# Removal of the staged-dump debugging path from the whole-layer kernel, with a tidied semaphore wait in the layer norm

A Trainium2 kernel in raw Bass, reviewed for correctness before it was run.

## The reference

~~~python
import jax, jax.numpy as jnp
from jax import lax
import numpy as np
D_MODEL = 1024
BATCH = 1
SEQ = 1024
DEPTH = 1
DEC_BATCH = 8
DEC_SEQ = 1
PAST_LEN = 2048
PAGE_SIZE = 128
H_A = 8
HD_A = 64
D_A = H_A * HD_A
D_LORA_W = 64
D_LORA_A = 64
D_LORA_G = 128
GN_EPS = 64e-5
H_Q = 8
H_KV = 2
G_Q = H_Q // H_KV
HD_B = 64
D_B = H_Q * HD_B
WINDOW = 128
ATTN_BLOCK = 128
N_KEYS = 128
N_EXPERTS = N_KEYS * N_KEYS
PEER_HEADS = 8
PEER_DKEY = 256
PEER_HALF = PEER_DKEY // 2
PEER_TOPK = 16
PEER_BLOCK = 128
OFF_R = 0
OFF_K = OFF_R + D_A
OFF_V = OFF_K + D_A
OFF_WD = OFF_V + D_A
OFF_AD = OFF_WD + D_LORA_W
OFF_GD = OFF_AD + D_LORA_A
SHIFT_W = OFF_GD + D_LORA_G
OFF_Q = SHIFT_W
OFF_KB = OFF_Q + D_B
OFF_VB = OFF_KB + H_KV * HD_B
OFF_GA = OFF_VB + H_KV * HD_B
OFF_GB = OFF_GA + D_MODEL
D_IN = OFF_GB + D_MODEL
N_MOD = 6
LN_EPS = 1e-5
DEEPNORM_ALPHA = (2.0 * DEPTH) ** 0.25
DEEPNORM_BETA = (8.0 * DEPTH) ** -0.25
NEG_INF = -1e30
kernel_name = 'rwkv7_swa_sink_peer_deepnorm_step'
def _layernorm(x, g, b, eps=LN_EPS):
    xf = x.astype(jnp.float32)
    mu = jnp.mean(xf, -1, keepdims=True)
    var = jnp.mean(jnp.square(xf - mu), -1, keepdims=True)
    return ((xf - mu) * lax.rsqrt(var + eps) * g + b).astype(x.dtype)
def _alibi_slopes():
    return jnp.asarray(2.0 ** (-8.0 * np.arange(1, H_Q + 1) / H_Q), jnp.float32)
def _sink_attention(q, k, v, rel, valid, sinks):
    s = jnp.einsum('...qkgd,...skd->...kgqs', q, k).astype(jnp.float32) * (HD_B ** -0.5)
    slopes = _alibi_slopes().reshape(H_KV, G_Q, 1, 1)
    s = s - slopes * rel[..., None, None, :, :].astype(jnp.float32)
    s = jnp.where(valid[..., None, None, :, :], s, NEG_INF)
    sink = jnp.broadcast_to(sinks.astype(jnp.float32).reshape(H_KV, G_Q, 1, 1), s.shape[:-1] + (1,))
    p = jax.nn.softmax(jnp.concatenate([s, sink], axis=-1), axis=-1)[..., :-1]
    return jnp.einsum('...kgqs,...skd->...qkgd', p.astype(v.dtype), v)
def _banded_window_attention(q, k, v, sinks):
    n, t = q.shape[:2]
    nb = t // ATTN_BLOCK
    qb = q.reshape(n, nb, ATTN_BLOCK, H_KV, G_Q, HD_B)
    def band(z):
        zp = jnp.concatenate([jnp.zeros_like(z[:, :ATTN_BLOCK]), z], axis=1)
        zp = zp.reshape(n, nb + 1, ATTN_BLOCK, H_KV, HD_B)
        return jnp.concatenate([zp[:, :-1], zp[:, 1:]], axis=2)
    blk = jnp.arange(nb)[:, None, None]
    q_pos = blk * ATTN_BLOCK + jnp.arange(ATTN_BLOCK)[None, :, None]
    k_pos = (blk - 1) * ATTN_BLOCK + jnp.arange(2 * ATTN_BLOCK)[None, None, :]
    rel = q_pos - k_pos
    valid = (k_pos >= 0) & (rel >= 0) & (rel <= WINDOW)
    o = _sink_attention(qb, band(k), band(v), rel, valid, sinks)
    return o.reshape(n, t, H_KV, G_Q, HD_B)
def _buffer_window_attention(q, k, v, k_buf, v_buf, sinks):
    t, wb = q.shape[1], k_buf.shape[1]
    k_all = jnp.concatenate([k_buf, k.astype(k_buf.dtype)], axis=1)
    v_all = jnp.concatenate([v_buf, v.astype(v_buf.dtype)], axis=1)
    q_pos = PAST_LEN + jnp.arange(t)
    k_pos = PAST_LEN - wb + jnp.arange(wb + t)
    rel = q_pos[:, None] - k_pos[None, :]
    valid = (rel >= 0) & (rel <= WINDOW)
    o = _sink_attention(q, k_all, v_all, rel, valid, sinks)
    return o, k_all[:, -wb:], v_all[:, -wb:]
def _rwkv7_scan(r, w, k, v, kk, a, s0):
    def step(S, inp):
        r_t, w_t, k_t, v_t, kk_t, a_t = inp
        sa = jnp.einsum('nhij,nhj->nhi', S, -kk_t)
        S = (S * w_t[:, :, None, :] + sa[..., None] * (kk_t * a_t)[:, :, None, :]
             + v_t[..., None] * k_t[:, :, None, :])
        return S, jnp.einsum('nhij,nhj->nhi', S, r_t)
    xs = tuple(jnp.moveaxis(z, 1, 0) for z in (r, w, k, v, kk, a))
    S, ys = lax.scan(step, s0, xs)
    return jnp.moveaxis(ys, 0, 1), S
def _mixer(h, shift_prev, wkv0, k_buf, v_buf, lp):
    n, t, _ = h.shape
    f32 = jnp.float32
    p = h @ lp['w_in']
    ps = p[..., :SHIFT_W]
    prev = jnp.concatenate([shift_prev[:, None].astype(ps.dtype), ps[:, :-1]], axis=1)
    xs = ps + (prev - ps) * lp['mu_shift']
    heads = lambda z: z.reshape(n, t, H_A, HD_A)
    r = xs[..., OFF_R:OFF_K].astype(f32)
    k = xs[..., OFF_K:OFF_V].astype(f32)
    v = xs[..., OFF_V:OFF_WD].astype(f32)
    wd = xs[..., OFF_WD:OFF_AD]
    ad = xs[..., OFF_AD:OFF_GD]
    gd = xs[..., OFF_GD:SHIFT_W]
    w_log = -jax.nn.softplus(-(lp['rwkv_w0'] + jnp.tanh(wd) @ lp['rwkv_w2']).astype(f32)) - 0.5
    decay = jnp.exp(-jnp.exp(w_log))
    a = jax.nn.sigmoid((lp['rwkv_a0'] + ad @ lp['rwkv_a2']).astype(f32))
    g = jax.nn.sigmoid(gd) @ lp['rwkv_g2']
    kk = heads(k * lp['rwkv_k_k'])
    kk = kk / jnp.maximum(jnp.sqrt(jnp.sum(jnp.square(kk), -1, keepdims=True)), 1e-12)
    k = k * (1.0 + (a - 1.0) * lp['rwkv_k_a'])
    r, k, v, a, decay = heads(r), heads(k), heads(v), heads(a), heads(decay)
    y, wkv_new = _rwkv7_scan(r, decay, k, v, kk, a, wkv0.astype(f32))
    mu = jnp.mean(y, -1, keepdims=True)
    var = jnp.mean(jnp.square(y - mu), -1, keepdims=True)
    y = ((y - mu) * lax.rsqrt(var + GN_EPS)).reshape(n, t, D_A) * lp['rwkv_gn_g'] + lp['rwkv_gn_b']
    bonus = jnp.sum(r * k * lp['rwkv_r_k'], -1, keepdims=True) * v
    y_a = ((y + bonus.reshape(n, t, D_A)).astype(h.dtype) * g) @ lp['w_pa']
    q = p[..., OFF_Q:OFF_KB].reshape(n, t, H_KV, G_Q, HD_B)
    kb = p[..., OFF_KB:OFF_VB].reshape(n, t, H_KV, HD_B)
    vb = p[..., OFF_VB:OFF_GA].reshape(n, t, H_KV, HD_B)
    if k_buf is None:
        ob = _banded_window_attention(q, kb, vb, lp['attn_sinks'])
        k_new, v_new = kb[:, -WINDOW:], vb[:, -WINDOW:]
    else:
        ob, k_new, v_new = _buffer_window_attention(q, kb, vb, k_buf, v_buf, lp['attn_sinks'])
    y_b = ob.reshape(n, t, D_B) @ lp['w_pb']
    merged = jax.nn.sigmoid(p[..., OFF_GA:OFF_GB]) * y_a + jax.nn.sigmoid(p[..., OFF_GB:D_IN]) * y_b
    return merged @ lp['w_o'], ps[:, -1], wkv_new, k_new, v_new
def _peer(h, lp):
    n, t, d = h.shape
    xf = h.reshape(n * t, d)
    m = xf.shape[0]
    xp = jnp.pad(xf, ((0, (-m) % PEER_BLOCK), (0, 0)))
    blocks = xp.reshape(-1, PEER_BLOCK, d)
    def one_block(xb):
        q = (xb @ lp['peer_wq']).astype(jnp.float32).reshape(PEER_BLOCK, PEER_HEADS, 2, PEER_HALF)
        s1 = jnp.einsum('bhd,kd->bhk', q[:, :, 0], lp['peer_sub_keys'][0].astype(jnp.float32))
        s2 = jnp.einsum('bhd,kd->bhk', q[:, :, 1], lp['peer_sub_keys'][1].astype(jnp.float32))
        v1, i1 = lax.top_k(s1, PEER_TOPK)
        v2, i2 = lax.top_k(s2, PEER_TOPK)
        cand = (v1[..., :, None] + v2[..., None, :]).reshape(PEER_BLOCK, PEER_HEADS, PEER_TOPK * PEER_TOPK)
        sc, ci = lax.top_k(cand, PEER_TOPK)
        e1 = jnp.take_along_axis(i1, ci // PEER_TOPK, axis=-1)
        e2 = jnp.take_along_axis(i2, ci % PEER_TOPK, axis=-1)
        idx = (e1 * N_KEYS + e2).reshape(PEER_BLOCK, PEER_HEADS * PEER_TOPK)
        gate = jax.nn.softmax(sc, axis=-1).reshape(PEER_BLOCK, PEER_HEADS * PEER_TOPK)
        u = lp['peer_u'][idx]
        act = jax.nn.gelu(jnp.einsum('bkd,bd->bk', u, xb).astype(jnp.float32), approximate=False)
        return jnp.einsum('bk,bkd->bd', (gate * act).astype(xb.dtype), lp['peer_v'][idx])
    out = lax.map(one_block, blocks)
    return out.reshape(-1, d)[:m].reshape(n, t, d)
def _layer(x, c, shift_prev, wkv0, k_buf, v_buf, lp):
    mod = (jax.nn.silu(c) @ lp['w_ada'] + lp['b_ada'])[:, None, :]
    sh_m, sc_m, gt_m, sh_f, sc_f, gt_f = jnp.split(mod, N_MOD, axis=-1)
    mix, shift_new, wkv_new, k_new, v_new = _mixer(x * (1.0 + sc_m) + sh_m, shift_prev, wkv0, k_buf, v_buf, lp)
    x = _layernorm(DEEPNORM_ALPHA * x + gt_m * mix, lp['ln1_g'], lp['ln1_b'])
    ff = _peer(x * (1.0 + sc_f) + sh_f, lp)
    x = _layernorm(DEEPNORM_ALPHA * x + gt_f * ff, lp['ln2_g'], lp['ln2_b'])
    return x, (shift_new, wkv_new, k_new, v_new)
def setup_inputs(seed: int = 0) -> dict:
    key = jax.random.key(seed)
    ks = iter(jax.random.split(key, 40))
    nrm = lambda shape, scale: scale * jax.random.normal(next(ks), shape, jnp.float32)
    L, D = DEPTH, D_MODEL
    wb = min(WINDOW, PAST_LEN)
    return {
        'x_prompt': nrm((BATCH, SEQ, D), 1.0),
        'x_sample': nrm((DEC_BATCH, DEC_SEQ, D), 1.0),
        'state_wkv': nrm((L, DEC_BATCH, H_A, HD_A, HD_A), 0.1),
        'state_shift': nrm((L, DEC_BATCH, SHIFT_W), 1.0),
        'cache_k_win': nrm((L, DEC_BATCH, wb, H_KV, HD_B), 1.0),
        'cache_v_win': nrm((L, DEC_BATCH, wb, H_KV, HD_B), 1.0),
        'c_prompt': nrm((BATCH, D), 1.0),
        'c_sample': nrm((DEC_BATCH, D), 1.0),
        'ln_in_g': 1.0 + nrm((D,), 0.05),
        'ln_in_b': nrm((D,), 0.02),
        'w_ada': nrm((L, D, N_MOD * D), 0.5 * D ** -0.5),
        'b_ada': nrm((L, N_MOD * D), 0.02),
        'w_in': nrm((L, D, D_IN), D ** -0.5),
        'mu_shift': jax.random.uniform(next(ks), (L, SHIFT_W), jnp.float32),
        'rwkv_w0': jax.random.uniform(next(ks), (L, D_A), jnp.float32, -6.0, -1.0),
        'rwkv_w2': nrm((L, D_LORA_W, D_A), 0.5 * D_LORA_W ** -0.5),
        'rwkv_a0': nrm((L, D_A), 0.5),
        'rwkv_a2': nrm((L, D_LORA_A, D_A), D_LORA_A ** -0.5),
        'rwkv_g2': nrm((L, D_LORA_G, D_A), D_LORA_G ** -0.5),
        'rwkv_k_k': 0.85 + nrm((L, D_A), 0.1),
        'rwkv_k_a': 1.0 + nrm((L, D_A), 0.1),
        'rwkv_r_k': nrm((L, H_A, HD_A), 0.1),
        'rwkv_gn_g': 1.0 + nrm((L, D_A), 0.05),
        'rwkv_gn_b': nrm((L, D_A), 0.02),
        'attn_sinks': nrm((L, H_Q), 1.0),
        'w_pa': nrm((L, D_A, D), DEEPNORM_BETA * D_A ** -0.5),
        'w_pb': nrm((L, D_B, D), DEEPNORM_BETA * D_B ** -0.5),
        'w_o': nrm((L, D, D), DEEPNORM_BETA * D ** -0.5),
        'ln1_g': 1.0 + nrm((L, D), 0.05),
        'ln1_b': nrm((L, D), 0.02),
        'peer_wq': nrm((L, D, PEER_HEADS * PEER_DKEY), D ** -0.5),
        'peer_sub_keys': nrm((L, 2, N_KEYS, PEER_HALF), PEER_HALF ** -0.5),
        'peer_u': nrm((L, N_EXPERTS, D), D ** -0.5),
        'peer_v': nrm((L, N_EXPERTS, D), DEEPNORM_BETA),
        'ln2_g': 1.0 + nrm((L, D), 0.05),
        'ln2_b': nrm((L, D), 0.02),
    }
def reference(x_prompt, x_sample, state_wkv, state_shift, cache_k_win, cache_v_win, c_prompt, c_sample,
              ln_in_g, ln_in_b, w_ada, b_ada, w_in, mu_shift, rwkv_w0, rwkv_w2, rwkv_a0, rwkv_a2, rwkv_g2,
              rwkv_k_k, rwkv_k_a, rwkv_r_k, rwkv_gn_g, rwkv_gn_b, attn_sinks, w_pa, w_pb, w_o, ln1_g, ln1_b,
              peer_wq, peer_sub_keys, peer_u, peer_v, ln2_g, ln2_b):
    xp = _layernorm(x_prompt, ln_in_g, ln_in_b)
    xs = _layernorm(x_sample, ln_in_g, ln_in_b)
    n_p = xp.shape[0]
    st_p, st_s = [], []
    for l in range(DEPTH):
        lp = {
            'w_ada': w_ada[l], 'b_ada': b_ada[l], 'w_in': w_in[l], 'mu_shift': mu_shift[l],
            'rwkv_w0': rwkv_w0[l], 'rwkv_w2': rwkv_w2[l], 'rwkv_a0': rwkv_a0[l], 'rwkv_a2': rwkv_a2[l],
            'rwkv_g2': rwkv_g2[l], 'rwkv_k_k': rwkv_k_k[l], 'rwkv_k_a': rwkv_k_a[l], 'rwkv_r_k': rwkv_r_k[l],
            'rwkv_gn_g': rwkv_gn_g[l], 'rwkv_gn_b': rwkv_gn_b[l], 'attn_sinks': attn_sinks[l],
            'w_pa': w_pa[l], 'w_pb': w_pb[l], 'w_o': w_o[l], 'ln1_g': ln1_g[l], 'ln1_b': ln1_b[l],
            'peer_wq': peer_wq[l], 'peer_sub_keys': peer_sub_keys[l], 'peer_u': peer_u[l],
            'peer_v': peer_v[l], 'ln2_g': ln2_g[l], 'ln2_b': ln2_b[l],
        }
        xp, sp = _layer(xp, c_prompt, jnp.zeros((n_p, SHIFT_W), xp.dtype),
                        jnp.zeros((n_p, H_A, HD_A, HD_A), jnp.float32), None, None, lp)
        xs, ss = _layer(xs, c_sample, state_shift[l], state_wkv[l], cache_k_win[l], cache_v_win[l], lp)
        st_p.append(sp)
        st_s.append(ss)
    stk = lambda sts, i: jnp.stack([s[i] for s in sts])
    return (xp, xs, stk(st_p, 1), stk(st_s, 1), stk(st_p, 0), stk(st_s, 0),
            stk(st_p, 2), stk(st_s, 2), stk(st_p, 3), stk(st_s, 3))
_drawn_inputs = setup_inputs
def setup_inputs(seed=0):
    import zlib
    import numpy as np
    out = dict(_drawn_inputs(seed))
    spreads = {}
    factors = {'rwkv_r_k': 5.447,
     'rwkv_gn_g': 31.842,
     'rwkv_gn_b': 64.0,
     'attn_sinks': 36.732,
     'ln2_b': 2.939,
     'w_pb': 3.047}
    for name, (base, spread) in spreads.items():
        noise = np.random.default_rng([zlib.crc32(name.encode()), seed]).standard_normal(out[name].shape)
        drawn = base * np.exp(spread * noise) if base else spread * noise
        out[name] = __import__('jax').numpy.asarray(drawn.astype(out[name].dtype))
    for name, factor in factors.items():
        out[name] = (out[name] * factor).astype(out[name].dtype)
    return out
~~~

## The kernel before

This version passed the check below.

Parts that the change does not touch are left out, as marked.

~~~python
from contextlib import ExitStack
import concourse.bass as bass
from concourse import mybir
F32 = mybir.dt.float32
F32R = mybir.dt.float32r
U32 = mybir.dt.uint32
ALU = mybir.AluOpType
ACT = mybir.ActivationFunctionType
AX_X = mybir.AxisListType.X
P = 128
D = 1024
KD = D // P
TP = 1024
NS = 8
T = TP + NS
NT = 3
TN = T // NT
HD = 64
NP = 4
NMOD = 48
C = 64
NC = TP // C
DECAY = 0.6065306597126334
ALPHA = 2.0 ** 0.25
LN_EPS = 1e-5
GN_EPS = 64e-5
WIN = 128
NB = TP // WIN
NEG = -1e30
NH = 8
TOPK = 16
NKEY = 128
SCALE = HD ** -0.5
CONST = {}
VEC = {}
# ... lines 36 to 41 left out
LEVELS = (2, 4, 8, 16, 32)
NCONST = _layout(CONST, [("ident", 128), ("ident64", 64), ("headsum", 128), ("mean", 128), ("headmean", 128),
# ... lines 44 to 46 left out
NVEC = _layout(VEC, [("ln_in_g", 8), ("ln_in_b", 8), ("ln1_g", 8), ("ln1_b", 8), ("ln2_g", 8), ("ln2_b", 8),
                     ("b_ada", NMOD), ("mu", 14), ("w0", 4), ("a0", 4), ("k_k", 4), ("k_a", 4), ("r_k", 4),
                     ("gn_g", 4), ("gn_b", 4)])
SH_M, SC_M, GT_M, SH_F, SC_F, GT_F = (8 * i for i in range(6))
def carry(eng, sem):
    eng.sem_inc(sem, 1)
class Chain:
    def __init__(self, eng, sem):
        self.eng, self.sem, self.base, self.n = eng, sem, 0, 0
    def __call__(self, ins):
        self.n += 1
        ins.then_inc(self.sem, 1)
        self.eng.wait_ge(self.sem, self.base + self.n + 1)
    def enter(self, i, per):
        self.start = self.base + self.n
        self.base, self.n, self.per = i * per + self.start, 0, per
    def leave(self, turns):
        assert self.n == self.per, f"links per turn: {self.n}, not {self.per}"
        self.base, self.n = self.start + turns * self.per, 0
def kernel_program(nc, io, dbg):
    with ExitStack() as top:
        def sb(stack, name, shape, dt=F32):
            return stack.enter_context(nc.sbuf_tensor(name, shape, dt))
        def pb(stack, name, shape, dt=F32):
            return stack.enter_context(nc.psum_tensor(name, shape, dt))
        def sm(stack, *names):
            sems = [nc.alloc_semaphore(n) for n in names]
            for s in sems:
                nc.gpsimd.sem_inc(s, 1)
            nc.all_engine_barrier()
            stack.callback(nc.clear_and_free_semaphores, sems)
            return sems
        consts = sb(top, "consts", [P, NCONST])
        vecs = sb(top, "vecs", [P, NVEC])
        mod = sb(top, "mod", [P, NMOD, 1 + NS])
        x = sb(top, "x", [P, KD, T])
        env = dict(nc=nc, io=io, sb=sb, pb=pb, sm=sm, consts=consts, vecs=vecs, mod=mod, x=x, dbg=dbg)
        modulation_and_input(**env)
        with ExitStack() as mix:
            env["h"] = sb(mix, "h", [P, KD, T])
            layernorm(**env, name="in", modulate=(SC_M, SH_M))
            if dbg.get("stop") == 1:
                dump(**env, what={"x": x, "h": env["h"], "mod": mod}); return
            env["ya"] = sb(mix, "ya", [P, NP, T])
            env["ob"] = sb(mix, "ob", [P, NP, T])
            with ExitStack() as rw:
                for n in ("kt", "kh", "bh", "vt"):
                    env[n] = sb(rw, n, [P, NP, T])
                env["sgd"] = sb(rw, "sgd", [P, T])
                env["pc"] = sb(rw, "pc", [P, NP, NC])
                env["ws"] = sb(rw, "ws", [P, NP, NS])
                rwkv_inputs(**env)
                if dbg.get("stop") == 2:
                    dump(**env, what={n: env[n] for n in ("ya", "kt", "kh", "bh", "vt", "ob", "ws", "pc", "sgd")}); return
                rwkv_scan(**env)
                if dbg.get("stop") == 3:
                    dump(**env, what={n: env[n] for n in ("ya",)}); return
                rwkv_samples(**env)
            attention(**env)
            if dbg.get("stop") == 4:
                dump(**env, what={n: env[n] for n in ("ya", "ob")}); return
            env["merged"] = sb(mix, "merged", [P, KD, T])
            merge(**env)
            if dbg.get("stop") == 5:
                dump(**env, what={n: env[n] for n in ("merged",)}); return
            mixer_output(**env)
        with ExitStack() as pr:
            env["hh"] = sb(pr, "hh", [P, KD, T], F32R)
            env["hl"] = sb(pr, "hl", [P, KD, T], F32R)
            with ExitStack() as q:
                env["h"] = sb(q, "h_peer", [P, KD, T])
                layernorm(**env, name="1", modulate=(SC_F, SH_F))
                if dbg.get("stop") == 6:
                    dump(**env, what={n: env[n] for n in ("x", "h")}); return
                split_input(**env)
                peer_queries(**env)
            env["slots"] = sb(pr, "slots", [P, 3, T])
            peer_select(**env)
            if dbg.get("stop") == 7:
                dump(**env, what={"slots": env["slots"]}); return
            peer_gates(**env)
        with ExitStack() as ex:
            acc = sb(ex, "acc", [P, KD, T])
            peer_experts(**env, acc=acc)
            peer_output(**env, acc=acc)
            if dbg.get("stop") == 8:
                dump(**env, what={"acc": acc}); return
        env["h"] = None
        layernorm(**env, name="2")
        store_output(**env)
def col(consts, name):
    at, n = CONST[name]
    return consts[:, at:at + n]
def vec(vecs, name, k=None):
    at, n = VEC[name]
    return vecs[:, at:at + n] if k is None else vecs[:, at + k:at + k + 1]
def dump(nc, io, sm, dbg, what, **_):
    with ExitStack() as ph:
        dumped, = sm(ph, "dumped")
        with nc.Block() as block:
            @block.sync
            def _(sp):
                for n, (name, t) in enumerate(what.items()):
                    d = nc.dram_tensor("dbg_" + name, list(t.shape), F32, kind="ExternalOutput").ap()
                    sp.dma_start(d, t[:]).then_inc(dumped, 16)
                sp.wait_ge(dumped, 16 * len(what) + 1)
def modulation_and_input(nc, io, sb, pb, sm, consts, vecs, mod, x, **_):
    TURNS, SLOTS = 6, 2
    with ExitStack() as ph:
        c = sb(ph, "c", [P, KD, 1 + NS])
        c_sig = sb(ph, "c_sig", [P, KD, 1 + NS])
        slab = sb(ph, "slab", [P, SLOTS, KD, 512])
        row = sb(ph, "row", [1 + NS, SLOTS, 512])
        row_ps = [pb(ph, f"row_ps{s}", [1 + NS, 512]) for s in range(SLOTS)]
        turned_ps = [pb(ph, f"turned_ps{s}", [P, 4, 1 + NS]) for s in range(SLOTS)]
        (c_loaded, small_loaded, x_loaded, slab0_loaded, slab1_loaded, sig_ready, silu_ready, slab_free,
         row_summed, row_free, row_ready, turned, turned_free, chain, carried) = sm(
            ph, "c_loaded", "small_loaded", "x_loaded", "slab0_loaded", "slab1_loaded", "sig_ready", "silu_ready",
            "slab_free", "row_summed", "row_free", "row_ready", "turned", "turned_free", "mod_chain", "mod_carried")
        slab_loaded = (slab0_loaded, slab1_loaded)
        with nc.Block() as block:
            @block.sync
            def _(sp):
                sp.dma_start(c[:], io["c"]).then_inc(c_loaded, 16)
                sp.dma_start(vecs[:], io["vecs"]).then_inc(small_loaded, 16)
                sp.dma_start(consts[:], io["consts"]).then_inc(small_loaded, 16)
                with sp.Fori(0, TURNS) as i:
# ... lines 174 to 189 left out
            def _(dve):
# ... lines 191 to 196 left out
                with dve.Fori(0, TURNS) as i:
                    for s in range(SLOTS):
                        dve.wait_ge(turned, i * SLOTS + s + 2)
                        at = VEC["b_ada"][0]
                        bias = vecs[:, bass.ds(i * (4 * SLOTS) + (4 * s + at), 4)].unsqueeze(2).to_broadcast([P, 4, 1 + NS])
                        nc.vector.tensor_tensor(mod[:, bass.ds(i * (4 * SLOTS) + 4 * s, 4), :], turned_ps[s][:], bias,
                                                ALU.add).then_inc(turned_free, 1)
                dve.wait_ge(turned_free, TURNS * SLOTS + 1)
                for m in (SC_M, SC_F):
                    link(nc.vector.tensor_scalar_add(mod[:, m:m + 8, :], mod[:, m:m + 8, :], 1.0))
            @block.tensor
            def _(pe):
# ... lines 209 to 230 left out
def layernorm(nc, io, sb, pb, sm, consts, vecs, mod, x, h, name, modulate=None, **_):
    g, b = f"ln_{name}_g" if name == "in" else f"ln{name}_g", f"ln_{name}_b" if name == "in" else f"ln{name}_b"
    with ExitStack() as ph:
# ... lines 234 to 236 left out
        var_ps = pb(ph, f"var_ps_{name}", [P, NT, 512])
        mean_summed, mean_ready, centred, squared, var_summed, std_ready, chain = sm(
            ph, *(f"{n}_{name}" for n in ("mean_summed", "mean_ready", "centred", "squared", "var_summed",
                                          "std_ready", "ln_chain")))
        flat = stat[:].rearrange("p t n -> p (t n)")
        with nc.Block() as block:
            @block.tensor
            def _(pe):
# ... lines 245 to 247 left out
                                              start=k == 0, stop=k == KD - 1)
                mm.then_inc(mean_summed, 1)
                for k in range(KD):
                    pe.wait_ge(squared, k + 2)
                    for t in range(NT):
                        mm = nc.tensor.matmul(var_ps[:, t, 0:TN], col(consts, "mean"), square[:, k % 2, t],
                                              start=k == 0, stop=k == KD - 1)
                    mm.then_inc(var_summed, 1)
            @block.scalar
            def _(act):
                act.wait_ge(mean_summed, 2)
                nc.scalar.activation(stat[:], mean_ps[:, :, 0:TN], ACT.Copy).then_inc(mean_ready, 1)
                for k in range(KD):
                    act.wait_ge(centred, k + 2)
                    if k >= 2:
                        act.wait_ge(var_summed, k - 1 + 1)
                    nc.scalar.activation(square[:, k % 2].rearrange("p t n -> p (t n)"), x[:, k], ACT.Square)\
                        .then_inc(squared, 1)
                act.wait_ge(var_summed, KD + 1)
                nc.scalar.activation(stat[:], var_ps[:, :, 0:TN], ACT.Sqrt, bias=col(consts, "ln_eps"))\
                    .then_inc(std_ready, 1)
            @block.vector
            def _(dve):
                link = Chain(dve, chain)
                dve.wait_ge(mean_ready, 2)
                for k in range(KD):
                    nc.vector.tensor_tensor(x[:, k], x[:, k], flat, ALU.subtract).then_inc(centred, 1)
                dve.wait_ge(std_ready, 2)
                link(nc.vector.reciprocal(flat, flat))
                for k in range(KD):
                    link(nc.vector.tensor_tensor(x[:, k], x[:, k], flat, ALU.mult))
                    link(nc.vector.tensor_scalar(x[:, k], x[:, k], vec(vecs, g, k), vec(vecs, b, k), ALU.mult, ALU.add))
                    if modulate:
                        sc, sh = (m + k for m in modulate)
                        nc.vector.tensor_scalar(h[:, k, 0:TP], x[:, k, 0:TP], mod[:, sc, 0:1], mod[:, sh, 0:1],
                                                ALU.mult, ALU.add).then_inc(chain, 1)
                        link.n += 1
                        link(nc.vector.tensor_tensor(h[:, k, TP:T], x[:, k, TP:T], mod[:, sc, 1:], ALU.mult))
                        link(nc.vector.tensor_tensor(h[:, k, TP:T], h[:, k, TP:T], mod[:, sh, 1:], ALU.add))
def rwkv_inputs(nc, io, sb, pb, sm, consts, vecs, mod, x, h, ya, ob, kt, kh, bh, vt, sgd, pc, ws, **_):
    with ExitStack() as ph:
# ... lines 289 to 308 left out
        with nc.Block() as block:
            @block.sync
            def _(sp):
                sp.dma_start(io["x_saved"], x[:]).then_inc(x_saved, 16)
# ... lines 313 to 375 left out
            def _(act):
# ... lines 377 to 383 left out
                act.wait_ge(mixed, 3)
                nc.scalar.activation(sgd[:], sgd[:], ACT.Sigmoid).then_inc(tanh_ready, 1)
                with act.Fori(0, NP) as p:
                    act.wait_ge(turn_done, p + 1)
# ... lines 388 to 392 left out
                    nc.scalar.activation(tiles(sz), ps[1][:, :, 0:TN], ACT.Sigmoid,
                                         bias=vecs[:, bass.ds(p + VEC["w0"][0], 1)]).then_inc(taken, 1)
                    act.wait_ge(summed, p * 7 + 8)
                    act.wait_ge(mixed, p * 3 + 4)
                    nc.scalar.activation(a[:, 1:].rearrange("p (t n) -> p t n", t=NT), ps[0][:, :, 0:TN], ACT.Sigmoid,
                                         bias=vecs[:, bass.ds(p + VEC["a0"][0], 1)]).then_inc(taken, 1)
                    act.wait_ge(summed, p * 7 + 9)
                    act.wait_ge(mixed, p * 3 + 5)
# ... lines 401 to 414 left out
            def _(dve):
                link = Chain(dve, chain)
                V = nc.vector
# ... lines 418 to 435 left out
                with dve.Fori(0, NP) as p:
# ... lines 437 to 447 left out
                    link(V.tensor_scalar(at(kt), at(kh), feature("k_k"), None, ALU.mult))
                    V.tensor_tensor(tmp[:], at(kt), at(kt), ALU.mult).then_inc(sq_ready, 1)
                    dve.wait_ge(taken, p * 6 + 7)
                    link(V.tensor_tensor_scan(decay[:, 1:], reset[:], sz[:], 0.0, ALU.mult, ALU.add))
# ... lines 452 to 469 left out
                    dve.wait_ge(exp_ready, p * 3 + 2)
                    V.tensor_tensor(prompt(ya), prompt(ya), decay[:, 1:1 + TP], ALU.mult).then_inc(chain, 1)
                    link.n += 1
                    V.tensor_copy(ws[:, bass.ds(p, 1), :], decay[:, 1 + TP:1 + T].unsqueeze(1)).then_inc(chain, 1)
                    link.n += 1
                    link(V.tensor_copy(pc[:, bass.ds(p, 1), :], decay[:, 1:1 + TP].rearrange("p (c s) -> p c s", s=C)[:, :, C - 1].unsqueeze(1)))
                    dve.sem_inc(exp_used, 1)
                    dve.wait_ge(exp_ready, p * 3 + 3)
                    V.tensor_tensor(prompt(bh), prompt(bh), decay[:, 1:1 + TP], ALU.mult).then_inc(chain, 1)
                    link.n += 1
                    link(V.tensor_tensor(prompt(kh), prompt(kh), decay[:, 1:1 + TP], ALU.mult))
# ... lines 481 to 489 left out
def rwkv_scan(nc, io, sb, pb, sm, consts, x, ya, kt, kh, bh, vt, pc, **_):
    NL = len(LEVELS)
    with ExitStack() as ph:
        room = x[:].rearrange("p k n -> p (k n)")
        at = [0]
        def rows(*shape):
            n = 1
            for v in shape:
# ... lines 498 to 530 left out
        with nc.Block() as block:
            @block.gpsimd
            def _(pool):
                link = Chain(pool, pool_chain)
                with pool.Fori(0, NC) as c:
                    pool.wait_ge(out_summed, c + 1)
                    G = nc.gpsimd
                    G.tensor_copy(kr[:, :, 0], chunk(kt, c)).then_inc(staged, 1)
                    G.tensor_copy(kr[:, :, 1], chunk(ya, c)).then_inc(staged, 1)
                    G.tensor_copy(bhc, chunk(bh, c)).then_inc(staged, 1)
                    G.tensor_copy(khc, chunk(kh, c)).then_inc(staged, 1)
                    G.tensor_copy(vtc, chunk(vt, c)).then_inc(staged, 1)
                    pool.wait_ge(masked, c * 6 + 7)
                    for n, s in enumerate(LEVELS):
# ... lines 545 to 607 left out
            def _(act):
                with act.Fori(0, NC) as c:
# ... lines 610 to 619 left out
                    act.wait_ge(out_summed, c + 2)
                    nc.scalar.activation(chunk(ya, c), seq_ps[:, 0], ACT.Copy).then_inc(y_ready, 1)
            @block.vector
            def _(dve):
                link = Chain(dve, chain)
                V = nc.vector
# ... lines 626 to 659 left out
def rwkv_samples(nc, io, sb, pb, sm, consts, vecs, x, ya, ob, kt, kh, bh, vt, sgd, ws, **_):
    with ExitStack() as ph:
# ... lines 662 to 672 left out
        with nc.Block() as block:
# ... lines 674 to 680 left out
            def _(pe):
                for n, (src, out) in enumerate(((part, sum_ps), (part2, spread_ps), (part, sum_ps))):
                    pe.wait_ge(part_ready, n + 2)
                    for p in range(NP):
# ... lines 685 to 688 left out
            def _(dve):
                link = Chain(dve, chain)
                V = nc.vector
                dve.wait_ge(loaded, 17)
                V.tensor_tensor(part, state, spread(kt), ALU.mult).then_inc(part_ready, 1)
                V.tensor_tensor(part2, unit, spread(vt), ALU.mult).then_inc(part_ready, 1)
                decay = ws[:].unsqueeze(3).to_broadcast([P, NP, NS, HD])
                link(V.tensor_tensor(state, state, decay, ALU.mult))
                dve.wait_ge(summed, 2)
                link(V.tensor_tensor(part, sum_ps[:], spread(bh), ALU.mult))
                link(V.tensor_tensor(state, state, part, ALU.subtract))
                dve.wait_ge(summed, 3)
                link(V.tensor_tensor(part2, spread_ps[:], spread(kh), ALU.mult))
                link(V.tensor_tensor(state, state, part2, ALU.add))
                dve.sem_inc(state_ready, 1)
                V.tensor_tensor(part, state, spread(ya), ALU.mult).then_inc(part_ready, 1)
                dve.wait_ge(summed, 4)
                link(V.tensor_tensor(part2, sum_ps[:], unit, ALU.mult))
                V.tensor_reduce(ya[:, :, TP:T], part2, AX_X, ALU.add).then_inc(used, 1)
    with ExitStack() as ph:
        square = [sb(ph, f"gn_sq{q}", [P, NT, TN]) for q in range(2)]
        g2 = sb(ph, "g2_gn", [P, NP, P])
        m_ps = pb(ph, "m_ps", [P, NT, 512])
        g_ps = pb(ph, "g_ps", [P, NT, 512])
        (g2_loaded, mean_summed, centred, squared, var_summed, std_ready, std_used, gate_summed, gated, chain) = sm(
            ph, "g2_loaded", "gn_mean_summed", "gn_centred", "gn_squared", "gn_var_summed", "gn_std_ready",
            "gn_std_used", "gate_summed", "gated", "gn_chain")
        def tiles(t):
            return t.rearrange("p (t n) -> p t n", t=NT)
        with nc.Block() as block:
            @block.sync
            def _(sp):
                sp.dma_start(g2[:], io["g2"]).then_inc(g2_loaded, 16)
            @block.tensor
            def _(pe):
                pe.wait_ge(g2_loaded, 17)
                for p in range(NP):
                    for t in range(NT):
                        mm = nc.tensor.matmul(m_ps[:, t, 0:TN], col(consts, "headmean"), ya[:, p, t * TN:(t + 1) * TN],
                                              start=True, stop=True)
                    mm.then_inc(mean_summed, 1)
                    if p:
                        pe.wait_ge(gated, p + 1)
                    for t in range(NT):
                        mm = nc.tensor.matmul(g_ps[:, t, 0:TN], g2[:, p], sgd[:, t * TN:(t + 1) * TN],
                                              start=True, stop=True)
                    mm.then_inc(gate_summed, 1)
                    pe.wait_ge(squared, p + 2)
                    for t in range(NT):
                        mm = nc.tensor.matmul(m_ps[:, t, 0:TN], col(consts, "headmean"), square[0][:, t],
                                              start=True, stop=True)
                    mm.then_inc(var_summed, 1)
                    pe.wait_ge(std_ready, p + 2)
            @block.scalar
            def _(act):
                for p in range(NP):
                    act.wait_ge(centred, p + 2)
                    if p:
                        act.wait_ge(var_summed, p + 1)
                    nc.scalar.activation(square[0][:], tiles(ya[:, p]), ACT.Square).then_inc(squared, 1)
                    act.wait_ge(var_summed, p + 2)
                    if p:
                        act.wait_ge(std_used, p + 1)
# ... lines 752 to 754 left out
            def _(dve):
                link = Chain(dve, chain)
                V = nc.vector
                for p in range(NP):
                    y = ya[:, p]
                    dve.wait_ge(mean_summed, p + 2)
                    V.tensor_tensor(tiles(y), tiles(y), m_ps[:, :, 0:TN], ALU.subtract).then_inc(centred, 1)
                    dve.wait_ge(std_ready, p + 2)
                    link(V.reciprocal(square[1][:], square[1][:]))
                    V.tensor_tensor(tiles(y), tiles(y), square[1][:], ALU.mult).then_inc(std_used, 1)
                    dve.wait_ge(std_used, p + 2)
                    link(V.tensor_scalar(y, y, vec(vecs, "gn_g", p), vec(vecs, "gn_b", p), ALU.mult, ALU.add))
                    link(V.tensor_tensor(y, y, ob[:, p], ALU.add))
                    dve.wait_ge(gate_summed, p + 2)
                    V.tensor_tensor(tiles(y), tiles(y), g_ps[:, :, 0:TN], ALU.mult).then_inc(gated, 1)
def attention(nc, io, sb, pb, sm, consts, x, h, ob, dbg, **_):
    room = x[:].rearrange("p k n -> p (k n)")
    with ExitStack() as at:
        qkv = sb(at, "qkv", [P, 6, T])
        with ExitStack() as ph:
            w = sb(ph, "wqkv", [P, 2, KD, P])
            ps = [pb(ph, f"qkv_ps{s}", [P, NT, 512]) for s in range(2)]
            w0_loaded, w1_loaded, w_free, summed, taken = sm(ph, "wq0_loaded", "wq1_loaded", "wq_free", "qkv_summed",
                                                             "qkv_taken")
            project(nc, io["w_qkv"], 3, w, (w0_loaded, w1_loaded), w_free, summed, taken, ps, h,
                    lambda m: qkv[:, m, :].rearrange("p o (t n) -> p (o t) n", t=NT))
        if dbg.get("stop") == 41:
            return
        kt, vt = qkv[:, 4], qkv[:, 5]
        with ExitStack() as ph:
            k_pad = room[:, 0:WIN + TP]
            bias = sb(ph, "bias", [P, 2, NH * 2 * WIN])
            vtok = sb(ph, "vtok", [P, 1 + NB, P])
            qs = sb(ph, "qs", [P, NP, WIN])
            ks = sb(ph, "ks", [P, 2 * WIN])
            vs = sb(ph, "vs", [P, 2, P])
            s = sb(ph, "s", [P, NH, 2 * WIN])
            prob = sb(ph, "prob", [P, NH, 2 * WIN])
            prob_t = sb(ph, "prob_t", [P, NH, 2, P])
            stat = sb(ph, "att_stat", [P, 6, NH])
            sinks = sb(ph, "sinks", [P, NH])
            o = sb(ph, "o", [P, NP, 2, HD])
            s_ps = pb(ph, "s_ps", [P, NH, 2 * WIN])
# ... lines 798 to 805 left out
            with nc.Block() as block:
                @block.sync
                def _(sp):
                    sp.dma_start(bias[:], io["att_bias"]).then_inc(loaded, 16)
# ... lines 810 to 818 left out
                def _(pool):
                    G = nc.gpsimd
                    G.memset(k_pad[:, 0:WIN], 0.0).then_inc(padded, 1)
                    G.tensor_copy(k_pad[:, WIN:], kt[:, 0:TP]).then_inc(padded, 1)
                    G.memset(vtok[:, 0], 0.0).then_inc(padded, 1)
                    pool.wait_ge(padded, 4)
# ... lines 825 to 832 left out
                def _(pe):
                    for r in range(2):
                        for b in range(4):
                            mm = nc.tensor.transpose(pt_ps[:, b, 0], vt[:, (4 * r + b) * P:(4 * r + b + 1) * P], col(consts, "ident"))
                        mm.then_inc(v_turned, 1)
                        pe.wait_ge(v_taken, r + 2)
                    def body(b, _):
                        pe.wait_ge(staged, b * 3 + 4)
                        pe.wait_ge(biased, b + 1)
                        for kv, r in enumerate((slice(0, HD), slice(HD, P))):
                            for c in range(NP):
                                mm = nc.tensor.matmul(s_ps[:, 4 * kv + c], qs[r, c], ks[r], start=True, stop=True)
# ... lines 845 to 869 left out
                def _(act):
                    S = nc.scalar
# ... lines 872 to 874 left out
                    def body(b, _):
# ... lines 876 to 884 left out
                        act.wait_ge(o_turned, b + 2)
                        S.activation(ob[:, :, bass.ds(b * WIN, WIN)], ot_ps[:], ACT.Copy).then_inc(o_taken, 1)
                    both(act, body, None)
                @block.vector
                def _(dve):
                    link = Chain(dve, chain)
                    V = nc.vector
# ... lines 892 to 918 left out
        with ExitStack() as ph:
# ... lines 920 to 943 left out
            with nc.Block() as block:
# ... lines 945 to 957 left out
                def _(pe):
                    M = nc.tensor.matmul
# ... lines 960 to 963 left out
                    mm.then_inc(pe_step, 1)
                    nc.tensor.transpose(v_ps[:], vt[:, TP:T], col(consts, "ident")).then_inc(pe_step, 1)
                    pe.wait_ge(dve_step, 5)
                    pe.wait_ge(act_step, 2)
# ... lines 968 to 980 left out
                def _(act):
                    S = nc.scalar
# ... lines 983 to 998 left out
                def _(dve):
                    V = nc.vector
# ... lines 1001 to 1004 left out
                    V.tensor_copy(kw[:, :, 0:WIN - 1], kc[:, :, 1:WIN]).then_inc(kw_ready, 1)
                    V.tensor_copy(kw[:, :, WIN - 1], kt[:, TP:T]).then_inc(kw_ready, 1)
                    for kv, r in enumerate(halves):
                        step(V.tensor_tensor(prod[r, :, kv], qkv[r, 0:NP, TP:T].rearrange("p c b -> p b c"),
# ... lines 1009 to 1071 left out
def merge(nc, io, sb, pb, sm, h, ya, ob, merged, **_):
    K = (KD, NP, KD, NP)
    FROM = (0, 8, 12, 20)
    with ExitStack() as ph:
# ... lines 1076 to 1081 left out
        with nc.Block() as block:
# ... lines 1083 to 1119 left out
            def _(dve):
                link = Chain(dve, chain)
                V = nc.vector
# ... lines 1123 to 1135 left out
def mixer_output(nc, io, sb, pb, sm, mod, x, merged, **_):
    with ExitStack() as ph:
# ... lines 1138 to 1143 left out
        with nc.Block() as block:
# ... lines 1145 to 1167 left out
            def _(dve):
                link = Chain(dve, chain)
                V = nc.vector
# ... lines 1171 to 1185 left out
TILES = -(-T // P)
# ... lines 1187 to 1251 left out
TILES = -(-T // P)
E_SEL = 4
def peer_select(nc, io, sb, pb, sm, consts, hh, hl, slots, **_):
    with ExitStack() as ph:
        NJ = 2 * NH
        HJ = NJ // 2
# ... lines 1258 to 1280 left out
        LAST = TILES - 1
        def shape(t):
            return t[:].rearrange("p (h q) n -> p h (q n)", q=2).rearrange("p h (k a) -> p h k a", k=TOPK)
        def tiles(eng, body):
# ... lines 1285 to 1290 left out
        with nc.Block() as block:
# ... lines 1292 to 1349 left out
            def _(act):
                S = nc.scalar
# ... lines 1352 to 1358 left out
                def take(i, n):
                    act.wait_ge(turned, i + 2)
                    S.activation(slots[:, :, bass.ds(i * P, n)], t_ps[:, :, 0:n], ACT.Copy).then_inc(slots_taken, 1)
                def body(i, n):
                    for j in range(E_SEL):
# ... lines 1364 to 1375 left out
            def _(dve):
                link = Chain(dve, chain)
                V = nc.vector
# ... lines 1379 to 1438 left out
TB = 24
NTB = T // TB
def peer_gates(nc, io, sb, pb, sm, consts, hh, hl, slots, **_):
    GR = 4
    NG = TB // GR
    FIRST = TILES * E_SEL
    REST = NKEY - FIRST - 2 * NTB
    with ExitStack() as ph:
# ... lines 1447 to 1461 left out
        with nc.Block() as block:
            @block.vector
            def _(dve):
                V = nc.vector
# ... lines 1466 to 1553 left out
def peer_experts(nc, io, sb, pb, sm, acc, **_):
    GR, NGRP, NG_LOAD = 2, 4, 4
    TURNS = NKEY // (GR * NGRP)
    CH = GR * NGRP
    NO = KD * NT
    NBANK = 8
    with ExitStack() as ph:
# ... lines 1561 to 1573 left out
        with nc.Block() as block:
# ... lines 1575 to 1629 left out
            def _(dve):
                V = nc.vector
# ... lines 1632 to 1634 left out
                dve.sem_inc(summed, 2 * NO)
                V.memset(acc[:], 0.0).then_inc(cleared, 1)
                dve.wait_ge(cleared, 2)
                def weigh(i, c):
# ... lines 1639 to 1672 left out
def peer_output(nc, sm, mod, x, acc, **_):
    with ExitStack() as ph:
        chain, = sm(ph, "peer_out_chain")
        with nc.Block() as block:
            @block.vector
            def _(dve):
                V = nc.vector
                for k in range(KD):
                    V.tensor_scalar(acc[:, k, 0:TP], acc[:, k, 0:TP], mod[:, GT_F + k, 0:1], None, ALU.mult).then_inc(chain, 1)
                    V.tensor_tensor(acc[:, k, TP:T], acc[:, k, TP:T], mod[:, GT_F + k, 1:], ALU.mult).then_inc(chain, 1)
                for k in range(KD):
                    dve.wait_ge(chain, 2 * k + 3)
                    V.scalar_tensor_tensor(x[:, k], x[:, k], ALPHA, acc[:, k], ALU.mult, ALU.add).then_inc(chain, 1)
def store_output(nc, io, sm, x, **_):
    with ExitStack() as ph:
        stored, = sm(ph, "y_stored")
        with nc.Block() as block:
            @block.sync
            def _(sp):
                sp.dma_start(io["y_out"], x[:]).then_inc(stored, 16)
                sp.wait_ge(stored, 17)
def _consts():
# ... lines 1695 to 1702 left out
    put("ident64", np.tile(i64, (2, 1)))
# ... lines 1704 to 1707 left out
    put("upper", np.tile(c > r, (2, 1)))
    put("upper_incl", np.tile(c >= r, (2, 1)))
    put("first_u", np.tile((c == r + 1) & (r % 2 == 0), (2, 1)))
    put("first_l", np.tile((r == c + 1) & (c % 2 == 0), (2, 1)))
    for s in LEVELS:
        put(f"level{s}", np.tile((r // (2 * s) == c // (2 * s)) & (r % (2 * s) < s) & (c % (2 * s) >= s), (2, 1)))
    put("iota", np.tile(np.arange(P), (P, 1)))
    put("iota16", np.tile(np.arange(16), (P, 1)))
# ... lines 1716 to 1719 left out
def _host_inputs(v):
    import numpy as np
    v = {k: np.asarray(a) for k, a in v.items()}
    def fm(a):
        return np.ascontiguousarray(a.T.reshape(-1, P, a.shape[0]).transpose(1, 0, 2))
    def colblocks(a, width=P):
        k, n = a.shape
        return np.ascontiguousarray(a.reshape(k // P, P, n // width, width).transpose(2, 1, 0, 3))
    def percol(a):
# ... lines 1729 to 1733 left out
    out["w_ada"] = colblocks(v["w_ada"][0], 512)
    vecs = np.zeros((P, NVEC), np.float32)
    for name, src in (("ln_in_g", "ln_in_g"), ("ln_in_b", "ln_in_b"), ("ln1_g", "ln1_g"), ("ln1_b", "ln1_b"),
                      ("ln2_g", "ln2_g"), ("ln2_b", "ln2_b"), ("b_ada", "b_ada"), ("mu", "mu_shift"),
                      ("w0", "rwkv_w0"), ("a0", "rwkv_a0"), ("k_k", "rwkv_k_k"), ("k_a", "rwkv_k_a"),
                      ("r_k", "rwkv_r_k"), ("gn_g", "rwkv_gn_g"), ("gn_b", "rwkv_gn_b")):
        at, n = VEC[name]
        vecs[:, at:at + n] = percol(v[src].reshape(-1))
    out["vecs"] = vecs
    blocks = colblocks(v["w_in"][0])
    order = [12, 13] + [b for p in range(NP) for b in (p, 4 + p, 8 + p)]
# ... lines 1745 to 1769 left out
    b = -slopes[None, :, None] * rel[:, None, :]
    b = np.where(((rel >= 0) & (rel <= WIN))[:, None, :], b, NEG)
    first = np.where(np.arange(2 * WIN) < WIN, NEG, b)
    out["att_bias"] = np.stack([first, b], 1).reshape(P, 2, -1).astype(np.float32)
    out["sinks"] = np.ascontiguousarray(np.broadcast_to(v["attn_sinks"][0], (P, NH)))
    out["k_cache"] = np.ascontiguousarray(v["cache_k_win"][0].reshape(NS, WIN, P).transpose(2, 0, 1))
    out["v_cache"] = np.ascontiguousarray(v["cache_v_win"][0].reshape(NS, WIN, P).transpose(1, 0, 2))
    sb_ = np.zeros((64, WIN + 2), np.float32)
    sb_[:, 0:WIN + 1] = np.tile(-slopes[:, None] * (WIN - np.arange(WIN + 1)), (NS, 1))
    sb_[:, WIN + 1] = np.tile(v["attn_sinks"][0], NS)
    out["sample_bias"] = sb_
    return out
_OUTS = {"shift_out": (P, 14, 1 + NS), "wkv_prompt_out": (P, NP, HD),
         "wkv_sample_out": (P, NP, NS, HD), "k_win_prompt_out": (P, WIN), "v_win_prompt_out": (P, WIN),
         "y_out": (P, KD, T), "k_win_sample_out": (P, NS, WIN), "v_win_sample_out": (WIN, NS, P)}
_DEBUG = {}
def kernel(**inputs):
    import numpy as np
    import concourse.bacc as bacc
    from concourse.bass_utils import run_bass_kernel_spmd
    nc = bacc.Bacc("TRN2", target_bir_lowering=False, num_devices=1)
    arrays = _host_inputs(inputs)
    io = {n: nc.dram_tensor("in_" + n, a.shape, mybir.dt.from_np(a.dtype), kind="ExternalInput").ap()
          for n, a in arrays.items()}
    io["x_saved"] = nc.dram_tensor("x_saved", [P, KD, T], F32, kind="Internal").ap()
    io["gates"] = nc.dram_tensor("gates_saved", [P, NTB, NKEY, TB], F32, kind="Internal").ap()
    io["query_saved"] = nc.dram_tensor("query_saved", [P, 2 * NH, T], F32, kind="Internal").ap()
    io["hidden_saved"] = nc.dram_tensor("hidden_saved", [NKEY, P, T], F32, kind="Internal").ap()
    for n, shape in _OUTS.items():
        io[n] = nc.dram_tensor("out_" + n, shape, F32, kind="ExternalOutput").ap()
    kernel_program(nc, io, _DEBUG)
    r = run_bass_kernel_spmd(nc, [{"in_" + n: a for n, a in arrays.items()}], core_ids=[0]).results[0]
    if _DEBUG:
        return r
    def rows(a):
        return a.transpose(2, 1, 0).reshape(a.shape[2], -1)
    out = {n: np.asarray(r["out_" + n]) for n in _OUTS}
    y = rows(out["y_out"])
    shift = rows(out["shift_out"])
    wkv_p = out["wkv_prompt_out"].reshape(2, HD, NP, HD).transpose(2, 0, 3, 1).reshape(1, 1, 8, HD, HD)
    wkv_s = out["wkv_sample_out"].reshape(2, HD, NP, NS, HD).transpose(3, 2, 0, 4, 1).reshape(1, NS, 8, HD, HD)
    k_p, v_p = (out[f"{n}_win_prompt_out"].T.reshape(1, 1, WIN, 2, HD) for n in "kv")
    k_s = out["k_win_sample_out"].transpose(1, 2, 0).reshape(1, NS, WIN, 2, HD)
    v_s = out["v_win_sample_out"].transpose(1, 0, 2).reshape(1, NS, WIN, 2, HD)
    return (y[:TP][None], y[TP:][:, None], wkv_p, wkv_s, shift[0][None, None], shift[1:][None], k_p, k_s, v_p, v_s)
~~~

## The change

The change strips the debugging scaffold out of the kernel. The `dump` helper, the `_DEBUG` dictionary, the `dbg` argument and every `dbg.get("stop")` early return go away, so `kernel_program` always runs every phase in order. In the layer norm, the wait threshold that guards the two-slot `square` buffer is written as `k` instead of `k - 1 + 1`. The program emitted for the chip is meant to be the same as before.

~~~diff
--- before.py
+++ after.py
@@ -62,9 +62,9 @@
         self.base, self.n, self.per = i * per + self.start, 0, per
     def leave(self, turns):
         assert self.n == self.per, f"links per turn: {self.n}, not {self.per}"
         self.base, self.n = self.start + turns * self.per, 0
-def kernel_program(nc, io, dbg):
+def kernel_program(nc, io):
     with ExitStack() as top:
         def sb(stack, name, shape, dt=F32):
             return stack.enter_context(nc.sbuf_tensor(name, shape, dt))
         def pb(stack, name, shape, dt=F32):
@@ -79,15 +79,13 @@
         consts = sb(top, "consts", [P, NCONST])
         vecs = sb(top, "vecs", [P, NVEC])
         mod = sb(top, "mod", [P, NMOD, 1 + NS])
         x = sb(top, "x", [P, KD, T])
-        env = dict(nc=nc, io=io, sb=sb, pb=pb, sm=sm, consts=consts, vecs=vecs, mod=mod, x=x, dbg=dbg)
+        env = dict(nc=nc, io=io, sb=sb, pb=pb, sm=sm, consts=consts, vecs=vecs, mod=mod, x=x)
         modulation_and_input(**env)
         with ExitStack() as mix:
             env["h"] = sb(mix, "h", [P, KD, T])
             layernorm(**env, name="in", modulate=(SC_M, SH_M))
-            if dbg.get("stop") == 1:
-                dump(**env, what={"x": x, "h": env["h"], "mod": mod}); return
             env["ya"] = sb(mix, "ya", [P, NP, T])
             env["ob"] = sb(mix, "ob", [P, NP, T])
             with ExitStack() as rw:
                 for n in ("kt", "kh", "bh", "vt"):
@@ -95,43 +93,29 @@
                 env["sgd"] = sb(rw, "sgd", [P, T])
                 env["pc"] = sb(rw, "pc", [P, NP, NC])
                 env["ws"] = sb(rw, "ws", [P, NP, NS])
                 rwkv_inputs(**env)
-                if dbg.get("stop") == 2:
-                    dump(**env, what={n: env[n] for n in ("ya", "kt", "kh", "bh", "vt", "ob", "ws", "pc", "sgd")}); return
                 rwkv_scan(**env)
-                if dbg.get("stop") == 3:
-                    dump(**env, what={n: env[n] for n in ("ya",)}); return
                 rwkv_samples(**env)
             attention(**env)
-            if dbg.get("stop") == 4:
-                dump(**env, what={n: env[n] for n in ("ya", "ob")}); return
             env["merged"] = sb(mix, "merged", [P, KD, T])
             merge(**env)
-            if dbg.get("stop") == 5:
-                dump(**env, what={n: env[n] for n in ("merged",)}); return
             mixer_output(**env)
         with ExitStack() as pr:
             env["hh"] = sb(pr, "hh", [P, KD, T], F32R)
             env["hl"] = sb(pr, "hl", [P, KD, T], F32R)
             with ExitStack() as q:
                 env["h"] = sb(q, "h_peer", [P, KD, T])
                 layernorm(**env, name="1", modulate=(SC_F, SH_F))
-                if dbg.get("stop") == 6:
-                    dump(**env, what={n: env[n] for n in ("x", "h")}); return
                 split_input(**env)
                 peer_queries(**env)
             env["slots"] = sb(pr, "slots", [P, 3, T])
             peer_select(**env)
-            if dbg.get("stop") == 7:
-                dump(**env, what={"slots": env["slots"]}); return
             peer_gates(**env)
         with ExitStack() as ex:
             acc = sb(ex, "acc", [P, KD, T])
             peer_experts(**env, acc=acc)
             peer_output(**env, acc=acc)
-            if dbg.get("stop") == 8:
-                dump(**env, what={"acc": acc}); return
         env["h"] = None
         layernorm(**env, name="2")
         store_output(**env)
 def col(consts, name):
@@ -139,18 +123,8 @@
     return consts[:, at:at + n]
 def vec(vecs, name, k=None):
     at, n = VEC[name]
     return vecs[:, at:at + n] if k is None else vecs[:, at + k:at + k + 1]
-def dump(nc, io, sm, dbg, what, **_):
-    with ExitStack() as ph:
-        dumped, = sm(ph, "dumped")
-        with nc.Block() as block:
-            @block.sync
-            def _(sp):
-                for n, (name, t) in enumerate(what.items()):
-                    d = nc.dram_tensor("dbg_" + name, list(t.shape), F32, kind="ExternalOutput").ap()
-                    sp.dma_start(d, t[:]).then_inc(dumped, 16)
-                sp.wait_ge(dumped, 16 * len(what) + 1)
 def modulation_and_input(nc, io, sb, pb, sm, consts, vecs, mod, x, **_):
     TURNS, SLOTS = 6, 2
     with ExitStack() as ph:
         c = sb(ph, "c", [P, KD, 1 + NS])
@@ -259,9 +233,9 @@
                 nc.scalar.activation(stat[:], mean_ps[:, :, 0:TN], ACT.Copy).then_inc(mean_ready, 1)
                 for k in range(KD):
                     act.wait_ge(centred, k + 2)
                     if k >= 2:
-                        act.wait_ge(var_summed, k - 1 + 1)
+                        act.wait_ge(var_summed, k)
                     nc.scalar.activation(square[:, k % 2].rearrange("p t n -> p (t n)"), x[:, k], ACT.Square)\
                         .then_inc(squared, 1)
                 act.wait_ge(var_summed, KD + 1)
                 nc.scalar.activation(stat[:], var_ps[:, :, 0:TN], ACT.Sqrt, bias=col(consts, "ln_eps"))\
@@ -766,9 +740,9 @@
                     link(V.tensor_scalar(y, y, vec(vecs, "gn_g", p), vec(vecs, "gn_b", p), ALU.mult, ALU.add))
                     link(V.tensor_tensor(y, y, ob[:, p], ALU.add))
                     dve.wait_ge(gate_summed, p + 2)
                     V.tensor_tensor(tiles(y), tiles(y), g_ps[:, :, 0:TN], ALU.mult).then_inc(gated, 1)
-def attention(nc, io, sb, pb, sm, consts, x, h, ob, dbg, **_):
+def attention(nc, io, sb, pb, sm, consts, x, h, ob, **_):
     room = x[:].rearrange("p k n -> p (k n)")
     with ExitStack() as at:
         qkv = sb(at, "qkv", [P, 6, T])
         with ExitStack() as ph:
@@ -777,10 +751,8 @@
             w0_loaded, w1_loaded, w_free, summed, taken = sm(ph, "wq0_loaded", "wq1_loaded", "wq_free", "qkv_summed",
                                                              "qkv_taken")
             project(nc, io["w_qkv"], 3, w, (w0_loaded, w1_loaded), w_free, summed, taken, ps, h,
                     lambda m: qkv[:, m, :].rearrange("p o (t n) -> p (o t) n", t=NT))
-        if dbg.get("stop") == 41:
-            return
         kt, vt = qkv[:, 4], qkv[:, 5]
         with ExitStack() as ph:
             k_pad = room[:, 0:WIN + TP]
             bias = sb(ph, "bias", [P, 2, NH * 2 * WIN])
@@ -1781,9 +1753,8 @@
     return out
 _OUTS = {"shift_out": (P, 14, 1 + NS), "wkv_prompt_out": (P, NP, HD),
          "wkv_sample_out": (P, NP, NS, HD), "k_win_prompt_out": (P, WIN), "v_win_prompt_out": (P, WIN),
          "y_out": (P, KD, T), "k_win_sample_out": (P, NS, WIN), "v_win_sample_out": (WIN, NS, P)}
-_DEBUG = {}
 def kernel(**inputs):
     import numpy as np
     import concourse.bacc as bacc
     from concourse.bass_utils import run_bass_kernel_spmd
@@ -1796,12 +1767,10 @@
     io["query_saved"] = nc.dram_tensor("query_saved", [P, 2 * NH, T], F32, kind="Internal").ap()
     io["hidden_saved"] = nc.dram_tensor("hidden_saved", [NKEY, P, T], F32, kind="Internal").ap()
     for n, shape in _OUTS.items():
         io[n] = nc.dram_tensor("out_" + n, shape, F32, kind="ExternalOutput").ap()
-    kernel_program(nc, io, _DEBUG)
+    kernel_program(nc, io)
     r = run_bass_kernel_spmd(nc, [{"in_" + n: a for n, a in arrays.items()}], core_ids=[0]).results[0]
-    if _DEBUG:
-        return r
     def rows(a):
         return a.transpose(2, 1, 0).reshape(a.shape[2], -1)
     out = {n: np.asarray(r["out_" + n]) for n in _OUTS}
     y = rows(out["y_out"])
~~~

## The check

The check is the build for the chip, then a run in the instruction-level simulator with its race detector on. The run must end, and the outputs must be finite and agree with the reference within bounds. The ways it can end:

A. it passes
B. a data race: two accesses to the same memory (SBUF, PSUM or DRAM) that nothing orders, a PSUM bank conflict among them
C. a semaphore race: a wait that different increments can meet, or an increment or clear that is not ordered with a wait and can change what the wait sees
D. deadlock or hang: instructions wait on each other for ever, whether the build finds the cycle, the simulator stops, or the run times out
E. NaN or inf turns up in an output or on the way
F. wrong values: finite, but they differ from the reference by more than the check allows
G. a read of memory that was never written or still holds another tile's data, or an access out of bounds
H. the build refuses the kernel: no space, an operand or instruction that the hardware rules do not allow, or a check of the builder such as low-precision accumulation
I. the chip stops the program with an error

## The review, before the run

**What reaches the chip.** In the old version `_DEBUG = {}` was passed as `dbg`. Every `dbg.get("stop")` therefore returned None, and no comparison with 1 to 8 or 41 held. `dump` was never called, so its `dumped` semaphore and its `dbg_` DRAM tensors never existed. `if _DEBUG: return r` was false. Removing these lines removes no instruction, tensor, semaphore or barrier.

**Allocation order.** The `sb` calls for `consts`, `vecs`, `mod`, `x`, `h`, `ya`, `ob`, the `rw` group, `merged`, `hh`, `hl`, `slots` and `acc` keep their order and their stacks. Phase lifetimes and addresses are unchanged. The early returns only left the `with` blocks early, and none was taken.

**Arguments.** `env` no longer holds `dbg`. The visible functions that named it are `kernel_program`, `dump` and `attention`. `dump` is deleted, and the other two signatures are edited. The call is now `kernel_program(nc, io)`, matching `def kernel_program(nc, io):`. The other visible phase functions that receive `**env` do not name `dbg`, and end in `**_`. `project` is called with explicit arguments. `env["h"] = None` still precedes the last `layernorm`, which needs `h` but does not touch it without `modulate`.

**The edited wait.** `act.wait_ge(var_summed, k)` has the same value as `k - 1 + 1`. The threshold itself is also right:
- `sm` starts each semaphore at 1, and PE adds one to `var_summed` per `k`.
- At turn k, ACT overwrites `square[:, k % 2]`, last read by PE at turn k-2. After that turn `var_summed` is 1 + (k-1) = k.
- k=2 waits for 2, so PE turn 0 is done. k=7 waits for 7, so PE turn 5 is done, the last user of slot 1.
- Only PE increments `var_summed`, in program order, so no other increment can satisfy the wait early.

**Deadlock in that ring.** PE turn k waits `squared` at k+2, met once ACT finishes turn k. ACT turn k needs only PE turn k-2 and `centred` at k+2. DVE issues all eight subtractions after `mean_ready`, without waiting on ACT or PE again. There is no cycle.

**Reuse of `stat` and PSUM.** ACT reads `var_ps` for the Sqrt only after `var_summed` reaches `KD + 1` = 9, when all eight accumulation turns have finished. No PE write can then meet that read in a bank, the collision described in the Trainium skill's "PSUM — Partial Sum Buffer". The Sqrt overwrites `stat` after all squares, hence after all subtractions that read `flat`. DVE waits `std_ready` at 2 before the reciprocal.

**Repeated use.** `layernorm` runs three times, as "in", "1" and "2". Each run allocates its own semaphores and clears them on exit, as before.

**Attention.** The deleted return stood between the projection's `ExitStack` and `kt, vt = qkv[:, 4], qkv[:, 5]`. Indentation stays consistent and the following block still lies inside `at`.

**Host side.** `rows`, `out` and the returned tuple are unchanged. `np` is still imported, and no visible line refers to `_DEBUG` after the change.

**Numerics, shapes, dtypes.** No operand, scale, dtype or access pattern changes, and the previous version passed with this instruction stream.

**Least trust.** The only route to failure is a leftover `dbg` or `dump` reference in a part not shown, such as the rest of `attention`, `split_input` or `peer_queries`. That would raise a Python error before any simulation. The edit removes the parameter together with all visible uses, including the odd stop 41, which suggests a complete sweep.

Chances: A 96%, B 0.5%, C 0.5%, D 0.5%, E 0.2%, F 0.5%, G 0.3%, H 1.3%, I 0.2%.

Forecast: A

## The result

The version passed the check.

## Why

The version passes because the program that reaches the chip appears to be the one that already passed. Two things need showing: the deleted lines emitted nothing, and the one edited wait keeps its value.

**The deleted branches were dead.** In the earlier version `_DEBUG = {}` was handed over as `dbg`. Each `dbg.get("stop")` returned None, so no early return fired and `dump` was never called. Its `dumped` semaphore, the all-engine barrier inside `sm` and the `dbg_` tensors were therefore never part of the passing program. No barrier or allocation that orders two phases goes away. The order of the `sb`, `pb` and `sm` calls is unchanged in the code shown, so buffers keep their lifetimes.

**The parameter and its uses go together.** `env` loses `dbg`, and `attention` loses both its `dbg` parameter and the stop-41 test. If `attention` had kept the parameter, `attention(**env)` would have raised a Python error while the kernel was being traced. If the line `if dbg.get("stop") == 41:` had stayed alone, the name would have been undefined. A forgotten `if _DEBUG:` would have failed only after the simulator had run, because it stood below `run_bass_kernel_spmd`. The pass rules out such a leftover on any path that ran.

**The edited wait is the same number.** `act.wait_ge(var_summed, k)` replaces `k - 1 + 1`. Each semaphore starts at 1, and PE adds one for each `k` through `mm.then_inc(var_summed, 1)`. The slot `square[:, k % 2]` was last read in PE turn k-2, after which the value is 1 + (k-1) = k. At k=2 the wait asks for 2, which means PE turn 0 is done. At k=7 it asks for 7, which means PE turn 5 is done.

The increment hangs on the last of three matmuls. It stands for all three because matmuls complete in program order, as the Trainium skill's page "TensorE: Matmul & The Clock Gate" says.

**What a slip here would do (not run).**
- Had the simplification given `k - 1`, the wait at k=2 would ask for 1, the starting value. ACT could then overwrite slot 0 while PE still read it, which is a data race.
- With `k + 1`, ACT would wait for PE turn k-1, which needs only ACT turn k-1. That is correct but gives up the overlap of the two slots.
- With `k + 2`, ACT's wait comes before its square of turn k, and PE's `pe.wait_ge(squared, k + 2)` comes before its matmuls of turn k. ACT would wait for those matmuls and PE for that square, so both would stop for ever.

**Neighbouring orders stand.** `act.wait_ge(var_summed, KD + 1)` holds back the Sqrt's read of `var_ps` until all eight accumulation turns are done. By then ACT has also passed `centred` at 9, so no subtraction still reads `stat` when the Sqrt overwrites it.

**What the evidence does not settle.** Parts of the kernel are left out above, so the case for their own synchronisation rests on the two passes and not on reading. That the two emitted programs are identical is inferred from the source; no comparison of them is shown.

## On a chip

Nothing shown ran on a chip. The layer norm's Sqrt is a place to measure there: the Trainium skill's "ScalarE: Activation LUTs" gives sqrt a loose budget of 65536 ULP for table generation (58 ULP measured over [1,2)), and nothing shown says whether the simulator models that table.

## The review in hindsight

The forecast was right. Two steps support it. The first was noticing that `_DEBUG = {}` makes every `dbg.get("stop")` return None, so the deleted lines had emitted nothing. The second was deriving the threshold from the starting value of 1 and PE's count, "After that turn `var_summed` is 1 + (k-1) = k", instead of stopping at the fact that `k - 1 + 1` equals `k`.

It also placed the remaining risk correctly, in a leftover `dbg` or `dump` name in lines not printed, which would be a Python error rather than a race. It did not name the letter such an error would fall under. It could have said that a leftover `if _DEBUG:` in `kernel` would appear only after the simulation, though the diff removes that one visibly. Neither point bears on the result.

## What to carry to other kernels

When debugging code is removed, first settle whether it emitted anything under the default settings: a barrier, a semaphore, an allocation or an early return. If it emitted nothing, a main remaining risk is a leftover name or parameter, so match each removed argument with every signature and use. When a wait threshold is rewritten, recompute it from the semaphore's starting value and the increments of each turn, at the first and the last trip where the wait runs.
